# A change to a kernel

A Trainium2 kernel in Tile for eight cores. Each change is traced through the code before it is run; then its result is given, and at the end why.

## The inputs

From the reference program:

~~~python
D_MODEL = 1024
BATCH = 1
SEQ = 256
DEPTH = 2
GRID_W = 64
CTX_LEN = 256
N_MIXERS = 2
HEAD_DIM = 64
N_HEADS = D_MODEL // HEAD_DIM
DECAY_LORA = 64
AAA_LORA = 64
GATE_LORA = 128
CONV_W = 3
N_EXPERTS = 16
N_GROUPS = 4
EXPERTS_PER_GROUP = N_EXPERTS // N_GROUPS
TOP_K = 2
EXPERT_DIM = 512
N_RWKV = (DEPTH + N_MIXERS - 1) // N_MIXERS
N_SCONV = DEPTH // N_MIXERS
RMS_EPS = 1e-6
GN_EPS = 64e-5
L2_EPS = 1e-12
kernel_name = 'hybrid_rwkv7_shortconv_grouped_moe_prefix_dit'
_drawn_inputs = setup_float32
def setup_float32(seed: int = 0) -> dict:
    key = jax.random.key(0)
    ks = iter(jax.random.split(key, 48))
    def nrm(shape, scale):
        return scale * jax.random.normal(next(ks), shape, jnp.float32)
    def uni(shape, lo, hi):
        return jax.random.uniform(next(ks), shape, jnp.float32, lo, hi)
    d, na, nb = D_MODEL, N_RWKV, N_SCONV
    inv = d ** -0.5
    return {
        'x': nrm((BATCH, SEQ, d), 1.0),
        'c': nrm((BATCH, d), 1.0),
        'ctx': nrm((BATCH, CTX_LEN, d), 1.0),
        'c_ctx': nrm((d,), 1.0),
        'ada_w': nrm((DEPTH, d, 6 * d), 0.5 * inv),
        'ada_b': nrm((DEPTH, 6 * d), 0.01),
        'norm_g': 1.0 + nrm((DEPTH, 2, d), 0.02),
        'rw_mu': uni((na, 6, d), 0.0, 1.0),
        'rw_w_rkv': nrm((na, 3, d, d), inv),
        'rw_w0': uni((na, 2, d), -6.0, -1.0),
        'rw_w1': nrm((na, 2, d, DECAY_LORA), inv),
        'rw_w2': nrm((na, 2, DECAY_LORA, d), 0.1 * DECAY_LORA ** -0.5),
        'rw_a0': nrm((na, 2, d), 0.1),
        'rw_a1': nrm((na, 2, d, AAA_LORA), inv),
        'rw_a2': nrm((na, 2, AAA_LORA, d), 0.5 * AAA_LORA ** -0.5),
        'rw_g1': nrm((na, d, GATE_LORA), inv),
        'rw_g2': nrm((na, GATE_LORA, d), GATE_LORA ** -0.5),
        'rw_k_k': 0.85 + nrm((na, d), 0.05),
        'rw_k_a': 1.0 + nrm((na, d), 0.05),
        'rw_r_k': nrm((na, N_HEADS, HEAD_DIM), 0.1),
        'rw_gn_w': 1.0 + nrm((na, d), 0.02),
        'rw_gn_b': nrm((na, d), 0.01),
        'rw_w_o': nrm((na, d, d), inv),
        'sc_w_in': nrm((nb, d, 3 * d), inv),
        'sc_conv': nrm((nb, CONV_W, d), CONV_W ** -0.5),
        'sc_w_out': nrm((nb, d, d), inv),
        'router_w': nrm((d, N_EXPERTS), inv),
        'router_b': nrm((N_EXPERTS,), 0.01),
        'moe_w_gate': nrm((DEPTH, N_EXPERTS, d, EXPERT_DIM), inv),
        'moe_w_up': nrm((DEPTH, N_EXPERTS, d, EXPERT_DIM), inv),
        'moe_w_down': nrm((DEPTH, N_EXPERTS, EXPERT_DIM, d), EXPERT_DIM ** -0.5),
        'final_g': 1.0 + nrm((d,), 0.02),
    }
def setup_float32(seed=0):
    import zlib
    import numpy as np
    out = dict(_drawn_inputs(seed))
    spreads = {}
    factors = {'rw_w1': 8.0,
     'rw_w2': 4.591,
     'rw_r_k': 3.033,
     'rw_gn_w': 11.347,
     'rw_gn_b': 40.907,
     'final_g': 23.84}
    for name, (base, spread) in spreads.items():
        noise = np.random.default_rng([zlib.crc32(name.encode()), seed]).standard_normal(out[name].shape)
        drawn = base * np.exp(spread * noise) if base else spread * noise
        out[name] = __import__('jax').numpy.asarray(drawn.astype(out[name].dtype))
    for name, factor in factors.items():
        out[name] = (out[name] * factor).astype(out[name].dtype)
    return out
def setup_inputs():
    return {k: jnp.asarray(v).astype(jnp.bfloat16) for k, v in setup_float32(0).items()}
~~~

## The kernel

This version passes the check below. Parts that the changes do not touch are left out, as marked.

~~~python
import math
import numpy as np
import ml_dtypes
import concourse.bass as bass
from concourse import mybir
from concourse.kernels.custom_comms.mesh import (
    tile_mesh_allgather_device,
    tile_mesh_alltoall_device,
)
BF = mybir.dt.bfloat16
HF = mybir.dt.float16
F32 = mybir.dt.float32
I32 = mybir.dt.int32
A = mybir.AluOpType
AF = mybir.ActivationFunctionType
AX = mybir.AxisListType
X8 = ("core_a", "core_b", "hbm")
GROUPS = [list(range(8))]
# ... lines 19 to 59 left out
def bc(ap, n):
    return ap.to_broadcast(list(ap.shape[:-1]) + [n])
def kernel(tc, ins, outs):
    nc = tc.nc
    V, S, T, PO, SY = nc.vector, nc.scalar, nc.tensor, nc.gpsimd, nc.sync
    pid = nc.partition_id()
    out = outs[0]
    cdram = nc.inline_tensor(_consts(), name="cbf")
    idf_d = nc.inline_tensor(np.eye(128, dtype=np.float32), name="idf")
# ... lines 69 to 71 left out
    with tc.sbuf_pool(name="keep", bufs=1) as kp, tc.psum_pool(name="ps", bufs=8) as pp:
        def ps(dt=F32, n=512):
            t = pp.tile([128, n], dt, name="ps", tag="ps")
            return t
# ... lines 76 to 80 left out
        rp = rw_cm.__enter__()
# ... lines 82 to 89 left out
        S.dma_start(out=v0[0:8, :], in_=kview(ins["c"][:, :]))
        S.dma_start(out=v0[8:16, :], in_=ins["c_ctx"][:].rearrange("(k p) -> k p", p=128))
        ada0 = xp.tile([128, 8, 256], BF, name="ada0")
        xt = xp.tile([128, 4, 1024], BF, name="xt")
        SY.dma_start(out=xt[:, 0:2, :], in_=ins["x"][0].rearrange("(t p) d -> p t d", p=128))
        SY.dma_start(out=xt[:, 2:4, :], in_=ins["ctx"][0].rearrange("(t p) d -> p t d", p=128))
        SY.dma_start(out=cb[:], in_=cdram[:, :])
        SY.dma_start(out=ada0[:], in_=ins["ada_w"][0].rearrange("(k p) n -> p k n", p=128)[:, :, bass.ds(pid * 256, 256)])
        v2 = kp.tile([96, 128], BF, name="v2")
        S.dma_start(out=v2[:], in_=ins["ada_b"][:, :].rearrange("l (t p) -> (l t) p", p=128))
        v1 = kp.tile([80, 128], BF, name="v1")
        S.dma_start(out=v1[0:32, :], in_=ins["norm_g"][:, :, :].rearrange("a b (k p) -> (a b k) p", p=128))
        S.dma_start(out=v1[32:80, :], in_=kview(ins["rw_mu"][0]))
# ... lines 103 to 121 left out
        ident = cb[:, 0:128]
# ... lines 123 to 144 left out
        sqd = kp.tile([128, 1], F32, name="sqd")
        halfb = kp.tile([128, 1], F32, name="halfb")
        PO.memset(halfb[:], -0.5)
        ones = kp.tile([128, 128], BF, name="ones")
        PO.memset(ones[:], 1.0)
        identh = kp.tile([128, 128], HF, name="identh")
# ... lines 151 to 155 left out
        S.activation(th[:], p0[:, 0:16], AF.Tanh, scale=0.5)
# ... lines 157 to 160 left out
        mods = kp.tile([128, 96], F32, name="mods")
        mods_c = kp.tile([128, 16], F32, name="mods_c")
        hown = kp.tile([128, 8, 32], F32, name="hown")
        G1 = kp.tile([128, 8, 2], F32, name="G1")
        def newton_rsqrt(pool, x, shape, nm):
            y = pool.tile(shape, F32, name=f"nr_y{nm}")
            t = pool.tile(shape, F32, name=f"nr_t{nm}")
            V.tensor_scalar(y[:].bitcast(I32), x.bitcast(I32), -0.5, float(0x5F3759DF), A.mult, A.add)
            for _ in range(2):
                V.scalar_tensor_tensor(t[:], x, -0.5, y[:], A.mult, A.mult)
                V.tensor_tensor(t[:], t[:], y[:], A.mult)
                V.scalar_tensor_tensor(y[:], t[:], 1.5, y[:], A.add, A.mult)
            return y
        win = kp.tile([128, 8, 3, 128], BF, name="win")
        wo = kp.tile([128, 8, 1024], BF, name="wo")
        mw = {}
        MOE_NAMES = ("moe_w_gate", "moe_w_up", "moe_w_down")
        def moe_tiles(pool, l):
            for e in range(2):
                for nm in MOE_NAMES:
                    W = ins[nm][l, e]
                    mw[(l, e, nm)] = pool.tile([128, W.shape[0] // 128, W.shape[1]], BF, name=f"{nm}{l}{e}")
        def load_moe(l, es=(0, 1), names=MOE_NAMES):
# ... lines 184 to 190 stand in the diff
            pm = ps()
            for t in range(2):
                for k in range(8):
                    T.matmul(pm[:, t * 2:t * 2 + 2], lhsT=ada0[:, k, t * 128:(t + 1) * 128], rhs=scT[:, k, :], start=(k == 0), stop=(k == 7))
            mine0 = kp.tile([128, 4], F32, name="mine0")
            S.activation(mine0[:], pm[:, 0:4], AF.Copy)
            ev0 = kp.tile([128, 8, 4], F32, name="ev0")
            tile_mesh_allgather_device(tc, ev0[:], mine0[:], "R p f -> S p R f", replica_groups=GROUPS)
            p0 = ps(BF, 1024)
            T.transpose(p0[:, 0:96], v2[:], cb[0:96, 0:96])
            S.activation(adab[:], p0[:, 0:96], AF.Copy)
            p0 = ps(BF, 1024)
            T.transpose(p0[:, 0:80], v1[:], cb[0:80, 0:80])
            S.activation(vt[:, 0:80], p0[:, 0:80], AF.Copy)
# ... lines 205 to 207 left out
            PO.tensor_scalar(muh[:], mu, 0.5, None, A.mult)
            muF = kp.tile([128, 48], HF, name="muF")
            PO.tensor_copy(muF[:], mu)
            PO.tensor_scalar(mu1[:], mu, -1.0, 1.0, A.mult, A.add)
# ... lines 212 to 214 left out
            rkv = ep.tile([128, 3, 8, 128], BF, name="rkv")
            for t_ in (w1[:, 0, 0, 0:1], w1[:, 0, 1, 0:1], a1[:, 0, 0, 0:1], a1[:, 0, 1, 0:1], g1[:, 0, 0:1], rkv[:, 0, 0, 0:1], rkv[:, 1, 0, 0:1], rkv[:, 2, 0, 0:1]):
                PO.tensor_copy(t_, ev0[:, 0, 0:1])
            for d in range(2):
                SY.dma_start(out=w1[:, :, d, :], in_=ins["rw_w1"][0, d].rearrange("(k p) n -> p k n", p=128))
            for d in range(2):
                SY.dma_start(out=a1[:, :, d, :], in_=ins["rw_a1"][0, d].rearrange("(k p) n -> p k n", p=128))
            SY.dma_start(out=g1[:], in_=ins["rw_g1"][0].rearrange("(k p) n -> p k n", p=128))
# ... lines 223 to 229 stand in the diff
            SY.dma_start(out=idf[:], in_=idf_d[:, :])
            a2 = rp.tile([128, 128], BF, name="a2")
            SY.dma_start(out=a2[:], in_=ins["rw_a2"][0].rearrange("a r n -> (a r) n"))
            g2 = rp.tile([128, 128], BF, name="g2")
            SY.dma_start(out=g2[:], in_=ins["rw_g2"][0])
            ssq = kp.tile([128, 4], F32, name="ssq")
            xh = xp.tile([128, 4, 1024], HF, name="xh")
            for t in (0, 2):
                S.activation(xh[:, t, :], xt[:, t, :], AF.Square, accum_out=ssq[:, t:t + 1])
# ... lines 239 to 241 left out
            rs = newton_rsqrt(kp, ssq[:], [128, 4], "x")
            for t in (0, 1, 2):
                V.tensor_scalar(xh[:, t, :], xt[:, t, :], rs[:, t:t + 1], None, A.mult)
            S.activation(xh[:, 3, :], xt[:, 3, :], AF.Copy, scale=rs[:, 3:4])
            ev0v = ev0[:].rearrange("p r (t c) -> p (r t) c", c=2)
            V.tensor_tensor(mods[:, 0:16], ev0v[:, :, 0], adab[:, 0:16], A.add)
            V.tensor_tensor(mods_c[:], ev0v[:, :, 1], adab[:, 0:16], A.add)
            ng = vt[:, R_ng:R_ng + 32]
            V.scalar_tensor_tensor(G1[:, :, 0], mods[:, 8:16], 1.0, ng[:, 0:8], A.add, A.mult)
# ... lines 251 to 283 left out
            for k in range(8):
                S.activation(sw["k"][0][:, k], rkv[:, 1, k], AF.Copy, scale=mu1[:, 8 + k:9 + k])
# ... lines 286 to 288 left out
            plo = [ps() for _ in range(3)]
            for i, (wt, mi, n) in enumerate(((w1[:].rearrange("p k a b -> p k (a b)"), 3, 64), (a1[:].rearrange("p k a b -> p k (a b)"), 4, 64), (g1[:], 5, 32))):
                xm = ep.tile([128, 8, n], HF, name=f"xm{i}")
                (PO if mi == 5 else V).tensor_tensor(xm[:], xxo[:, :, 0:n], bc(muF[:, mi * 8:mi * 8 + 8].unsqueeze(2), n), A.mult)
                (PO if mi == 5 else V).tensor_tensor(xm[:], xm[:], xno[:, :, 0:n], A.add)
                for k in range(8):
                    T.matmul(plo[i][:, 0:n], lhsT=wt[:, k], rhs=xm[:, k, :], start=(k == 0), stop=(k == 7))
            for k4 in range(2):
                sl = slice(k4 * 4, k4 * 4 + 4)
                V.tensor_tensor(xsl[:, sl], xl[:, sl, :, 0:64], xl[:, sl, :, 2:66], A.add)
            lo = kp.tile([128, 160], HF, name="lo")
            S.activation(lo[:, 0:64], plo[0][:, 0:64], AF.Tanh)
            S.activation(lo[:, 128:160], plo[2][:, 0:32], AF.Tanh, scale=0.5)
            V.tensor_copy(lo[:, 64:128], plo[1][:, 0:64])
            evl = rp.tile([128, 8, 160], HF, name="evl")
            tile_mesh_allgather_device(tc, evl[:], lo[:], "R p f -> S p R f", replica_groups=GROUPS)
            pt = ps(BF, 1024)
            for k in range(8):
                T.transpose(pt[:, k * 32:(k + 1) * 32], xo[:, k * 128:(k + 1) * 128], cb[0:32, 0:32])
            S.activation(hown[:], pt[:, 0:256].rearrange("p (k t) -> p k t", k=8), AF.Copy)
            xp_cm.__exit__(None, None, None)
            moe_tiles(kp, 0)
            rwT = kp.tile([128, 8, 16], BF, name="rwT")
            for t_ in [rwT[:, 0, 0:1], wo[:, 0, 0:1]] + [mw[(0, e, nm)][:, 0, 0:1] for e in range(2) for nm in MOE_NAMES]:
                PO.tensor_copy(t_, evl[:, 0, 0:1])
            SY.dma_start(out=wo[:], in_=ins["rw_w_o"][0].rearrange("(k p) n -> p k n", p=128))
# ... lines 315 to 323 stand in the diff
            for nm, src, mi in (("k", rkv[:, 1], 1), ("r", rkv[:, 0], 0), ("v", rkv[:, 2], 2)):
                wa, wb = sw[nm]
                for k in range(8):
                    if nm == "r":
                        V.tensor_scalar(wa[:, k], src[:, k], mu1[:, mi * 8 + k:mi * 8 + k + 1], None, A.mult)
                    elif nm == "v":
                        S.activation(wa[:, k], src[:, k], AF.Copy, scale=mu1[:, mi * 8 + k:mi * 8 + k + 1])
                    V.tensor_scalar(wb[:, k], src[:, k], muh[:, mi * 8 + k:mi * 8 + k + 1], None, A.mult)
            def proj(nm, lat, o):
                wa, wb = sw[nm]
# ... lines 334 to 337 left out
            def proj512(nm):
                p = ps()
                proj(nm, True, p[:, 0:256])
                proj(nm, False, p[:, 256:512])
# ... lines 342 to 350 left out
            kT = rp.tile([128, 512], HF, name="kT")
            kkr = rp.tile([128, 512], HF, name="kkr")
            rT = rp.tile([128, 256], HF, name="rT")
            vtk = rp.tile([128, 4, 128], HF, name="vtk")
            gT = rp.tile([128, 256], HF, name="gT")
# ... lines 356 to 424 left out
            S.activation(vT[:], pv[:], AF.Copy)
            pvt = ps(HF, 1024)
            for j in range(4):
                T.transpose(pvt[:, j * 128:(j + 1) * 128], vT[:, j * 128:(j + 1) * 128], identh[:])
            S.activation(vtk[:].rearrange("p a b -> p (a b)"), pvt[:, 0:512], AF.Copy)
            st = []
            kdl = []
            for d in range(2):
                ee, en, ei, am, kd, Dc = dec[d]
                al = rp.tile([128, 512], BF, name=f"al{d}")
                V.tensor_tensor(c64(al[:]), c64(kkT[:]), ee, A.mult)
                rt = rp.tile([128, 256], BF, name=f"rt{d}")
                V.tensor_tensor(c64(rt[:]), c64(rT[:]), ei, A.mult)
                E_ = V if d == 0 else PO
                E_.tensor_tensor(am[:], am[:], kkT[:], A.mult)
                bt = rp.tile([128, 512], BF, name=f"bt{d}")
                E_.tensor_tensor(c64(bt[:]), c64(am[:]), en, A.mult)
                E_.tensor_tensor(kd[:], kd[:], kT[:], A.mult)
                kdl.append(kd)
                kt = rp.tile([128, 512], BF, name=f"kt{d}")
                E_.tensor_tensor(c64(kt[:]), c64(kd[:]), en, A.mult)
                st.append((al, rt, bt, kt, Dc))
            e1_cm.__exit__(None, None, None)
            ep_cm.__exit__(None, None, None)
            mp1_cm = tc.sbuf_pool(name="moe1", bufs=1, reuse_waits="tile")
            mp1 = mp1_cm.__enter__()
            moe_tiles(mp1, 1)
            ada_v = [mw[(1, 1, "moe_w_gate")][:], mw[(1, 1, "moe_w_up")][:], mw[(1, 1, "moe_w_down")][:].rearrange("p k (b n) -> p (k b) n", n=256)[:, 0:8, :]]
            SY.dma_start(out=ada_v[0], in_=ins["ada_w"][0].rearrange("(k p) n -> p k n", p=128)[:, :, bass.ds(pid * 512 + 2048, 512)])
# ... lines 454 to 459 stand in the diff
            u64 = lambda ap: ap.rearrange("p (u t) -> p u t", t=64)
            mb = lambda m, n: m.unsqueeze(1).to_broadcast([128, n, 64])
            started = set()
            pyl_ = []
            def ymm(j, h, hf, lhsT, rhs, last):
                key = hf
                if not pyl_:
                    pyl_.append(pp.tile([128, 512], F32, name="pyl", tag="ps"))
                T.matmul(pyl_[0][hs_(hf), (j * 2 + h) * 64:(j * 2 + h + 1) * 64], lhsT=lhsT, rhs=rhs, start=key not in started, stop=last, skip_group_check=True)
                started.add(key)
            res = [None, None]
            krs = [None, None]
            def chunk_dir(d):
# ... lines 473 to 480 left out
                def tok(*pairs):
                    for src, dst in pairs:
                        pt = ps(BF, 1024)
                        for j in range(4):
                            T.transpose(pt[:, j * 128:(j + 1) * 128], src[:, j * 128:(j + 1) * 128], ident)
                        S.activation(dst[:, :, 0:64].rearrange("p (h j) c -> p j h c", h=2), pt[:, 0:512].rearrange("p (j h c) -> p j h c", j=4, h=2), AF.Copy)
# ... lines 487 to 580 left out
                for lv, Lx in ((4, L), (5, L2)):
                    p3 = ps()
# ... lines 583 to 603 left out
                for j in range(4):
                    for kind in range(4):
                        for h in range(2):
                            for hf in range(2):
                                o, u = hs_(hf), h * 4 + j
                                js, js2 = slice(j * 64, j * 64 + 64), slice(256 + j * 64, 320 + j * 64)
                                if kind == 0:
                                    T.matmul(pMH[hf][hs_(h), js], lhsT=PQ[o, u, 0:64], rhs=btk[o, u, :], start=(j == 0), stop=False, skip_group_check=True)
# ... lines 612 to 617 left out
                                elif j < 2:
                                    T.matmul(pR[hf][hs_(h), js], lhsT=PQ[o, u, 0:64], rhs=KR[o, h, 4 + j, :], start=True, stop=True)
                MT = lc.tile([128, 4, 2, 64], BF, name=f"MT{d}")
                RT = lc.tile([128, 2, 2, 64], HF, name=f"RT{d}")
                for hf in range(2):
                    S.activation(MT[:, :, hf, :], u64(pMH[hf][:, 0:256]), AF.Copy)
                    V.tensor_copy(RT[:, :, hf, :], u64(pR[hf][:, 0:128]))
                yield
                res[d] = (MT, pMH, RT, Dc, KR, PQ)
                yield
            gens = [chunk_dir(0), chunk_dir(1)]
            rnd = 0
            while gens:
                rnd += 1
                if rnd == 11:
                    bz = rp.tile([128, 256], HF, name="bz")
                    PO.tensor_copy(bz[:, 0:1], krs[1][:, 1, 0, 0:1])
# ... lines 635 to 642 stand in the diff
                if rnd == 14:
                    pbz = ps()
                    for j in range(2):
                        T.matmul(pbz[:, j * 2:j * 2 + 2], lhsT=bz[:, j * 128:(j + 1) * 128], rhs=hsel, start=True, stop=True)
                    bonus = rp.tile([128, 4], F32, name="bonus")
                    S.activation(bonus[:], pbz[:, 0:4], AF.Copy)
                for g_ in list(gens):
# ... lines 650 to 657 left out
            def local(w):
                j, h = w // 2, w % 2
                u = h * 4 + j
                for d in range(2):
                    KR, PQ = res[d][4:6]
# ... lines 663 to 669 left out
            def modv(t):
                src, col = ada_v[t // 4], t % 4
                for k in range(8):
                    T.matmul(pm[:, t:t + 1], lhsT=src[:, k, col * 128:(col + 1) * 128], rhs=scT[:, k, 0:1], start=(k == 0), stop=(k == 7))
# ... lines 674 to 713 left out
            S.activation(mineb[:], pm[:, 0:10], AF.Copy)
            tile_mesh_allgather_device(tc, evb[:], mineb[:], "R p f -> S p R f", replica_groups=GROUPS)
# ... lines 716 to 722 left out
            S.activation(rr_[:], mv[:, :, 1], AF.Sqrt, bias=epsg[:])
            V.tensor_tensor(ysb[:], ysb[:], bc(mv[:, :, 0:1], 64), A.subtract)
            V.reciprocal(rr_[:], rr_[:])
            yn = lc.tile([128, 4, 64], HF, name="yn")
            for j in range(2):
                V.tensor_tensor(yn[:, 2 * j:2 * j + 2, :], ysb[:, 2 * j:2 * j + 2, :], bc(rr_[:, 2 * j:2 * j + 2].unsqueeze(2), 64), A.mult)
            ygf = lc.tile([128, 256], HF, name="ygf")
            for j in range(2):
                pt = ps(HF, 1024)
# ... lines 732 to 738 stand in the diff
            V.tensor_tensor(mods[:, 48:96].rearrange("p (r t) -> p r t", t=6), evb[:, :, 4:10], adab[:, 48:96].rearrange("p (r t) -> p r t", t=6), A.add)
            GG = kp.tile([128, 3, 8], F32, name="GG")
            ng = vt[:, R_ng:R_ng + 32]
            for i, (sc, g_) in enumerate(((32, 8), (56, 16), (80, 24))):
                V.tensor_scalar(GG[:, i, :], mods[:, sc:sc + 8], 1.0, None, A.add)
                V.tensor_tensor(GG[:, i, :], GG[:, i, :], ng[:, g_:g_ + 8], A.mult)
            SH = (24, 48, 72)
            wout = qp.tile([128, 8, 1024], BF, name="wout")
# ... lines 747 to 754 stand in the diff
                    for k in range(k0, k1):
                        T.matmul(self.pn[:, 0:32], lhsT=ones[:], rhs=self.sq[:, k, :], start=(k == 0), stop=(k == 7))
                    if self.gi is not None:
                        V.tensor_tensor(self.t0[:, k0:k1, :], hown[:, k0:k1, :], bc(GG[:, self.gi, k0:k1].unsqueeze(2), 32), A.mult)
                def rstd(self):
                    v_ = qb.tile([128, 32], F32, name="nv_")
                    S.activation(v_[:], self.pn[:, 0:32], AF.Sqrt, scale=1.0 / 1024, bias=epsn[:])
                    V.reciprocal(v_[:], v_[:])
                    return v_
                def gather(self, nw=9):
# ... lines 765 to 796 stand in the diff
                    g_ = qb.tile([128, n, 4, 4], F32, name=f"rk_g{nm}")
                    e_ = qb.tile([128, n, 4, 4], F32, name=f"rk_e{nm}")
                    V.tensor_tensor(g_[:], vi, vj, A.is_gt)
                    V.tensor_tensor(e_[:], vi, vj, A.is_equal)
                    V.tensor_tensor(e_[:], e_[:], tri[:].rearrange("p (a b) -> p a b", a=4).unsqueeze(1).to_broadcast([128, n, 4, 4]), A.mult)
                    V.tensor_tensor(g_[:], g_[:], e_[:], A.add)
# ... lines 803 to 896 stand in the diff
                    po = ps()
                    for n in (2 * n4, 2 * n4 + 1):
                        for k in range(8):
                            T.matmul(po[:, (n % 2) * 32:(n % 2) * 32 + 32], lhsT=w[:, k, n * 128:(n + 1) * 128], rhs=al[:, k, :], start=(k == 0), stop=(k == 7))
                    for n in (2 * n4, 2 * n4 + 1):
                        V.scalar_tensor_tensor(hown[:, n, :], po[:, (n % 2) * 32:(n % 2) * 32 + 32], mods[:, gt + n:gt + n + 1], hown[:, n, :], A.mult, A.add)
                for k0 in (0, 4, 6):
                    norm.piece(k0, 4 if k0 == 0 else k0 + 2)
            nm_ = Norm(0)
            def late(x):
                for s_ in range(3):
# ... lines 908 to 955 stand in the diff
~~~

## The check

Each version is built for the chip and then run in the instruction-level simulator with its race detector on. The run must end, and the outputs must be finite and agree with the reference within bounds. A version can fail by a data race, a semaphore race, a deadlock, NaN or inf, wrong values, a read of memory that it has not written, or a refusal by the build. The simulator fills memory that was never written with NaN and refuses most reads of bytes that still belong to an earlier tile. Tile gives a tile its slot at its first write; tiles of one tag take their slots in the order in which the code first writes them, while other ready work may be reordered; a deadlock over slots is found when the kernel is built.

## Change 1, to the kernel above

~~~diff
--- before.py
+++ after.py
@@ -184,7 +184,7 @@
             for e in es:
                 for nm in names:
                     SY.dma_start(out=mw[(l, e, nm)][:], in_=ins[nm][l, e].rearrange("(k p) n -> p k n", p=128))
-        yg = kp.tile([128, 256], HF, name="yg")
+        yg = kp.tile([128, 8, 2, 16], HF, name="yg")
         evb = kp.tile([128, 8, 10], F32, name="evb")
         mineb = kp.tile([128, 10], F32, name="mineb")
         if True:
@@ -223,7 +223,8 @@
             for i in (1, 0, 2):
                 SY.dma_start(out=rkv[:, i], in_=ins["rw_w_rkv"][0, i].rearrange("(k p) n -> p k n", p=128))
             xo = xp.tile([32, 1024], BF, name="xo")
-            SY.dma_start(out=xo[:], in_=ins["x"][0][bass.ds(pid * 32, 32), :])
+            for h in range(2):
+                SY.dma_start(out=xo[h * 16:h * 16 + 16, :], in_=ins["x"][0][h * 128:h * 128 + 128, :][bass.ds(pid * 16, 16), :])
             w2 = rp.tile([128, 128], BF, name="w2")
             SY.dma_start(out=w2[:], in_=ins["rw_w2"][0].rearrange("a r n -> (a r) n"))
             idf = kp.tile([128, 128], F32, name="idf")
@@ -315,9 +316,9 @@
             SY.dma_start(out=rwT[:], in_=ins["router_w"][:, :].rearrange("(k p) e -> p k e", p=128))
             rbB = kp.tile([128, 16], BF, name="rbB")
             SY.dma_start(out=rbB[:], in_=ins["router_b"][:].unsqueeze(0).to_broadcast([128, 16]))
-            fgB = kp.tile([128, 256], BF, name="fgB")
-            for q in range(4):
-                SY.dma_start(out=fgB[32 * q:32 * q + 32, :], in_=ins["final_g"][q * 256:(q + 1) * 256].unsqueeze(0).to_broadcast([32, 256]))
+            fgB = kp.tile([128, 128], BF, name="fgB")
+            for q in range(8):
+                SY.dma_start(out=fgB[16 * q:16 * q + 16, :], in_=ins["final_g"][q * 128:(q + 1) * 128].unsqueeze(0).to_broadcast([16, 128]))
             tri = kp.tile([128, 16], F32, name="tri")
             SY.dma_start(out=tri[:], in_=tri_d[:, :])
             load_moe(0, (0,))
@@ -454,6 +455,7 @@
             for a_, c0, n in ((1, 0, 512), (2, 512, 256)):
                 SY.dma_start(out=ada_v[a_], in_=ins["ada_w"][1].rearrange("(k p) n -> p k n", p=128)[:, :, bass.ds(pid * 768 + c0, n)])
             load_moe(0, (1,))
+            load_moe(1, (0,), MOE_NAMES[:2])
             lc_cm = tc.sbuf_pool(name="chunk", bufs=1, reuse_waits="tile")
             lc = lc_cm.__enter__()
             hs_ = lambda h: slice(h * 64, h * 64 + 64)
@@ -635,8 +637,9 @@
                     PO.tensor_tensor(bz[:], kdl[0][:, 0:256], kdl[1][:, 0:256], A.add)
                     PO.tensor_tensor(bz[:], bz[:], rT[:], A.mult)
                     PO.tensor_scalar(bz[:], bz[:], vt[:, R_rk:R_rk + 1], None, A.mult)
-                    up = rp.tile([128, 4, 66], HF, name="up")
-                    PO.memset(up[:], 0.0)
+                    ups = [rp.tile([128, 2, 66], HF, name=f"up{h}") for h in range(2)]
+                    for h in range(2):
+                        PO.memset(ups[h][:], 0.0)
                     cdg = rp.tile([128, 3, 128], HF, name="cdg")
                     for i in range(3):
                         PO.tensor_scalar(cdg[:, i, :], ident, vt[:, R_cv + i:R_cv + i + 1], None, A.mult)
@@ -732,7 +735,8 @@
                 js = slice(j * 128, (j + 1) * 128)
                 T.transpose(pt[:, 0:128], yn[:, 2 * j:2 * j + 2, :], identh[:])
                 S.activation(ygf[:, js], pt[:, 0:128], AF.Identity, scale=vt[:, R_gw:R_gw + 1], bias=vt[:, R_gb:R_gb + 1])
-                V.tensor_tensor(yg[:, js], ygf[:, js], gT[:, js], A.mult)
+                s16 = lambda ap: ap.rearrange("p (s t) -> p s t", s=8)
+                V.tensor_tensor(yg[:, :, j, :], s16(ygf[:, js]), s16(gT[:, js]), A.mult)
             lc_cm.__exit__(None, None, None)
         with tc.sbuf_pool(name="p2", bufs=1) as qp, tc.sbuf_pool(name="p2b", bufs=2) as qb:
             V.tensor_tensor(mods[:, 16:48].rearrange("p (r t) -> p r t", t=4), evb[:, :, 0:4], adab[:, 16:48].rearrange("p (r t) -> p r t", t=4), A.add)
@@ -747,8 +751,8 @@
             class Norm:
                 def __init__(self, gi=None):
                     self.gi = gi
-                    self.sq = qb.tile([128, 8, 32], BF, name="sq")
-                    self.t0 = qb.tile([128, 8, 32], F32, name="t0")
+                    self.sq = qp.tile([128, 8, 32], BF, name="sq")
+                    self.t0 = qp.tile([128, 8, 32], F32, name="t0")
                     self.pn = ps()
                 def piece(self, k0, k1):
                     S.activation(self.sq[:, k0:k1, :], hown[:, k0:k1, :], AF.Square)
@@ -765,32 +769,31 @@
                     i, t0 = self.gi, self.t0
                     r_ = self.rstd()
                     warm(nw, self.sq[:, 4:8, :], wo[:, 0, 0:512])
-                    mine = qb.tile([128, 8, 32], HF, name="hmine")
+                    mine = qp.tile([128, 8, 32], HF, name="hmine")
                     for E_, k0, k1 in ((V, 0, 5), (PO, 5, 8)):
                         n = k1 - k0
                         E_.tensor_tensor(t0[:, k0:k1, :], t0[:, k0:k1, :], r_[:].unsqueeze(1).to_broadcast([128, n, 32]), A.mult)
                         E_.tensor_tensor(mine[:, k0:k1, :], t0[:, k0:k1, :], bc(mods[:, SH[i] + k0:SH[i] + k1].unsqueeze(2), 32), A.add)
-                    ev = qb.tile([128, 8, 256], HF, name="ev")
+                    ev = qp.tile([128, 8, 256], HF, name="ev")
                     tile_mesh_allgather_device(tc, ev[:], mine[:].rearrange("p k t -> p (k t)"), "R p f -> S p R f", replica_groups=GROUPS)
                     return [ev[:, :, k * 32:(k + 1) * 32] for k in range(8)]
             def router_logits(hn):
                 pl = ps()
                 for k in range(8):
-                    T.matmul(pl[0:16, 0:256], lhsT=rwT[:, k, :], rhs=hn[k], start=(k == 0), stop=(k == 7))
-                lt = qb.tile([16, 256], F32, name="r_lt")
-                S.activation(lt[:], pl[0:16, 0:256], AF.Copy)
+                    T.matmul(pl[0:16, 0:128], lhsT=rwT[:, k, :], rhs=hn[k], start=(k == 0), stop=(k == 7))
+                lt = qb.tile([16, 128], F32, name="r_lt")
+                S.activation(lt[:], pl[0:16, 0:128], AF.Copy)
                 return lt
             def router(lt):
                 pl = ps()
-                for t in range(2):
-                    T.transpose(pl[:, t * 16:t * 16 + 16], lt[:, t * 128:(t + 1) * 128], idf[0:16, 0:16])
-                s = qb.tile([128, 32], F32, name="r_s")
-                V.tensor_scalar(s[:], pl[:, 0:32], -1.0, 80.0, A.mult, A.min)
+                T.transpose(pl[:, 0:16], lt[:], idf[0:16, 0:16])
+                s = qb.tile([128, 16], F32, name="r_s")
+                V.tensor_scalar(s[:], pl[:, 0:16], -1.0, 80.0, A.mult, A.min)
                 S.activation(s[:], s[:], AF.Exp)
                 V.tensor_scalar(s[:], s[:], 1.0, None, A.add)
                 V.reciprocal(s[:], s[:])
-                sel = qb.tile([128, 8, 4], F32, name="r_sel")
-                V.tensor_tensor(sel[:].rearrange("p (t g) e -> p t (g e)", t=2), s[:].rearrange("p (t x) -> p t x", t=2), rbB[:].unsqueeze(1).to_broadcast([128, 2, 16]), A.add)
+                sel = qb.tile([128, 4, 4], F32, name="r_sel")
+                V.tensor_tensor(sel[:].rearrange("p g e -> p (g e)"), s[:], rbB[:], A.add)
                 def ranks(v, n, nm):
                     vi = v.unsqueeze(2).to_broadcast([128, n, 4, 4])
                     vj = bc(v.unsqueeze(3), 4)
@@ -803,94 +806,172 @@
                     rk = qb.tile([128, n, 4], F32, name=f"rk_r{nm}")
                     V.tensor_reduce(rk[:], g_[:], AX.X, A.add)
                     return rk
-                rk = ranks(sel[:], 8, "e")
-                m2 = qb.tile([128, 8, 4], F32, name="r_m2")
+                rk = ranks(sel[:], 4, "e")
+                m2 = qb.tile([128, 4, 4], F32, name="r_m2")
                 V.tensor_scalar(m2[:], rk[:], 1.5, None, A.is_lt)
-                sm = qb.tile([128, 8, 4], F32, name="r_sm")
+                sm = qb.tile([128, 4, 4], F32, name="r_sm")
                 V.tensor_tensor(sm[:], sel[:], m2[:], A.mult)
-                gs = qb.tile([128, 2, 4], F32, name="r_gs")
-                V.tensor_reduce(gs[:].rearrange("p t g -> p (t g)"), sm[:], AX.X, A.add)
-                rg = ranks(gs[:], 2, "g")
+                gs = qb.tile([128, 1, 4], F32, name="r_gs")
+                V.tensor_reduce(gs[:, 0, :], sm[:], AX.X, A.add)
+                rg = ranks(gs[:], 1, "g")
                 V.tensor_scalar(rg[:], rg[:], 0.5, None, A.is_lt)
-                V.tensor_tensor(m2[:], m2[:], bc(rg[:].rearrange("p t g -> p (t g)").unsqueeze(2), 4), A.mult)
-                gate = qb.tile([128, 2, 16], F32, name="r_gate")
-                V.tensor_tensor(gate[:].rearrange("p t x -> p (t x)"), m2[:].rearrange("p g e -> p (g e)"), s[:], A.mult)
-                den = qb.tile([128, 2], F32, name="r_den")
+                V.tensor_tensor(m2[:], m2[:], bc(rg[:, 0, :].unsqueeze(2), 4), A.mult)
+                gate = qb.tile([128, 16], F32, name="r_gate")
+                den = qb.tile([128, 1], F32, name="r_den")
+                V.tensor_tensor(gate[:], m2[:].rearrange("p g e -> p (g e)"), s[:], A.mult)
                 V.tensor_reduce(den[:], gate[:], AX.X, A.add)
                 V.reciprocal(den[:], den[:])
-                cw = qb.tile([128, 2, 2], HF, name="r_cw")
-                for t in range(2):
-                    V.tensor_scalar(cw[:, t, :], gate[:, t, bass.ds(pid * 2, 2)], den[:, t:t + 1], 0.5, A.mult, A.mult)
+                cw = qb.tile([128, 2], HF, name="r_cw")
+                V.tensor_scalar(cw[:], gate[:, bass.ds(pid * 2, 2)], den[:], 0.5, A.mult, A.mult)
                 return cw
             def spread(cw):
                 pcb = ps()
                 for e in range(2):
-                    for t in range(2):
-                        T.matmul(pcb[:, e * 256 + t * 128:e * 256 + (t + 1) * 128], lhsT=cw[:, t, e:e + 1].to_broadcast([128, 128]), rhs=ident, start=True, stop=True)
-                cwb = qb.tile([128, 2, 256], HF, name="cwb")
-                V.tensor_copy(cwb[:].rearrange("p a b -> p (a b)"), pcb[:])
+                    T.matmul(pcb[:, e * 128:(e + 1) * 128], lhsT=cw[:, e:e + 1].to_broadcast([128, 128]), rhs=ident, start=True, stop=True)
+                cwb = qb.tile([128, 2, 128], HF, name="cwb")
+                V.tensor_copy(cwb[:].rearrange("p a b -> p (a b)"), pcb[:, 0:256])
                 return cwb
-            he = qp.tile([128, 8, 256], HF, name="he")
-            parts = [qp.tile([128, 8, n, 32], HF, name=f"part{n}") for n in (6, 2)]
-            recvs = [qp.tile([128, 8, n * 32], HF, name=f"rec{n}") for n in (6, 2)]
-            def moe(l, hn, norm):
-                lt = cw = cwb = None
-                pend = []
-                for e in range(2):
-                    wg, wu = mw[(l, e, "moe_w_gate")], mw[(l, e, "moe_w_up")]
-                    for m in range(4):
-                        pgu = ps()
-                        for k in range(8):
-                            T.matmul(pgu[:, 0:256], lhsT=wg[:, k, m * 128:(m + 1) * 128], rhs=hn[k], start=(k == 0), stop=(k == 7))
-                        for k in range(8):
-                            T.matmul(pgu[:, 256:512], lhsT=wu[:, k, m * 128:(m + 1) * 128], rhs=hn[k], start=(k == 0), stop=(k == 7))
-                        if e == 0 and m == 0:
-                            lt = router_logits(hn)
-                        if e == 0 and m == 1:
-                            cw = router(lt)
-                        tt = qb.tile([128, 256], F32, name="tt")
-                        S.activation(tt[:], pgu[:, 0:256], AF.Tanh, scale=0.5)
-                        V.scalar_tensor_tensor(tt[:], tt[:], 1.0, pgu[:, 0:256], A.add, A.mult)
-                        if cwb is None:
-                            V.tensor_tensor(he[:, e * 4 + m, :], tt[:], pgu[:, 256:512], A.mult)
-                            pend.append(m)
-                        else:
-                            V.tensor_tensor(tt[:], tt[:], pgu[:, 256:512], A.mult)
-                            V.tensor_tensor(he[:, e * 4 + m, :], tt[:], cwb[:, e, :], A.mult)
-                        if e == 1 and m == 1:
-                            cwb = spread(cw)
-                            V.tensor_tensor(he[:, 4:6, :], he[:, 4:6, :], cwb[:, 1:2, :].to_broadcast([128, 2, 256]), A.mult)
-                            V.tensor_tensor(he[:, 0:4, :], he[:, 0:4, :], cwb[:, 0:1, :].to_broadcast([128, 4, 256]), A.mult)
-                S.activation(sqd[:], he[:, 7, 0:1], AF.Square)
-                S.activation(sqd[:], sqd[:], AF.Sqrt)
+            hs = [qp.tile([128, 8, 16], F32, name=f"hs{h}") for h in range(2)]
+            hes = [qp.tile([128, 8, 128], HF, name=f"he{h}") for h in range(2)]
+            cws = {}
+            def gate_up(l, h, hn, e):
+                wg, wu = mw[(l, e, "moe_w_gate")], mw[(l, e, "moe_w_up")]
+                he = hes[h]
+                for mp in range(2):
+                    pgu = ps()
+                    for gu, w in ((0, wg), (1, wu)):
+                        for m in (0, 1):
+                            c0 = gu * 256 + m * 128
+                            m0 = (2 * mp + m) * 128
+                            for k in range(8):
+                                T.matmul(pgu[:, c0:c0 + 128], lhsT=w[:, k, m0:m0 + 128], rhs=hn[k], start=(k == 0), stop=(k == 7))
+                    if e == 0 and mp == 0:
+                        cws[h] = router_logits(hn)
+                    tt = qb.tile([128, 256], F32, name="tt")
+                    S.activation(tt[:], pgu[:, 0:256], AF.Tanh, scale=0.5)
+                    V.scalar_tensor_tensor(tt[:], tt[:], 1.0, pgu[:, 0:256], A.add, A.mult)
+                    hv = he[:, e * 4 + 2 * mp:e * 4 + 2 * mp + 2, :]
+                    V.tensor_tensor(hv.rearrange("p a b -> p (a b)"), tt[:], pgu[:, 256:512], A.mult)
+                    if e == 0 and mp == 1:
+                        cws[h] = router(cws[h])
+                    if e == 1 and mp == 0:
+                        cws[h] = spread(cws[h])
+                        V.tensor_tensor(he[:, 0:4, :], he[:, 0:4, :], cws[h][:, 0:1, :].to_broadcast([128, 4, 128]), A.mult)
+                    if e == 1:
+                        V.tensor_tensor(hv, hv, cws[h][:, 1:2, :].to_broadcast([128, 2, 128]), A.mult)
+            def down(l, h, groups=((0, 8),)):
                 gt2 = 40 + 48 * l
                 recs = []
-                for k0, k1 in ((0, 6), (6, 8)):
-                    nk_ = k1 - k0
-                    part = parts[k0 // 6]
+                for k0, k1 in groups:
+                    n_ = k1 - k0
+                    part = (qb if n_ == 8 else qp).tile([128, 8, n_, 16], HF, name=f"part{n_}")
                     for n in range(k0, k1):
                         po = ps()
                         for i in range(8):
                             wd = mw[(l, i // 4, "moe_w_down")]
-                            T.matmul(po[:, 0:256], lhsT=wd[:, i % 4, n * 128:(n + 1) * 128], rhs=he[:, i, :], start=(i == 0), stop=(i == 7))
-                        src = po[:, 0:256].rearrange("p (s t) -> p s t", s=8)
+                            T.matmul(po[:, 0:128], lhsT=wd[:, i % 4, n * 128:(n + 1) * 128], rhs=hes[h][:, i, :], start=(i == 0), stop=(i == 7))
+                        src = po[:, 0:128].rearrange("p (s t) -> p s t", s=8)
                         if n % 2 == 0:
                             S.activation(part[:, :, n - k0, :], src, AF.Copy, scale=mods[:, gt2 + n:gt2 + n + 1])
                         else:
                             V.tensor_scalar(part[:, :, n - k0, :], src, mods[:, gt2 + n:gt2 + n + 1], None, A.mult)
-                    rec = recvs[k0 // 6]
+                    rec = (qb if n_ == 8 else qp).tile([128, 8, n_ * 16], HF, name=f"rec{n_}")
                     tile_mesh_alltoall_device(tc, rec[:], part[:].rearrange("p s n t -> p s (n t)"), replica_groups=GROUPS)
                     recs.append((k0, k1, rec))
+                return recs
+            class HNorm:
+                def __init__(self, h):
+                    self.h = h
+                    self.sq = qb.tile([128, 8, 16], BF, name="hsq")
+                    self.pn = ps()
+                def piece(self, k0, k1):
+                    S.activation(self.sq[:, k0:k1, :], hs[self.h][:, k0:k1, :], AF.Square)
+                    for k in range(k0, k1):
+                        T.matmul(self.pn[:, 0:16], lhsT=ones[:], rhs=self.sq[:, k, :], start=(k == 0), stop=(k == 7))
+                def rstd(self):
+                    v_ = qb.tile([128, 16], F32, name="hnv")
+                    V.tensor_scalar(v_[:], self.pn[:, 0:16], 1.0 / 1024, 1e-6, A.mult, A.add)
+                    return newton_rsqrt(qb, v_[:], [128, 16], "h")
+                def gather(self, gi):
+                    t0 = qb.tile([128, 8, 16], F32, name="ht0")
+                    V.tensor_tensor(t0[:], hs[self.h][:], bc(GG[:, gi, :].unsqueeze(2), 16), A.mult)
+                    r_ = self.rstd()
+                    mine = qb.tile([128, 8, 16], HF, name="hmine2")
+                    V.tensor_tensor(t0[:], t0[:], r_[:].unsqueeze(1).to_broadcast([128, 8, 16]), A.mult)
+                    V.tensor_tensor(mine[:], t0[:], bc(mods[:, SH[gi]:SH[gi] + 8].unsqueeze(2), 16), A.add)
+                    ev = qb.tile([128, 8, 128], HF, name="hev")
+                    tile_mesh_allgather_device(tc, ev[:], mine[:].rearrange("p k t -> p (k t)"), "R p f -> S p R f", replica_groups=GROUPS)
+                    return [ev[:, :, k * 16:(k + 1) * 16] for k in range(8)]
+            def post(h, recs, first):
+                nm = HNorm(h)
                 for k0, k1, rec in recs:
-                    nk_ = k1 - k0
+                    n_ = k1 - k0
                     pr = ps()
                     for r in range(8):
-                        T.matmul(pr[:, 0:nk_ * 32], lhsT=identh[:], rhs=rec[:, r, :], start=(r == 0), stop=(r == 7))
-                    V.tensor_tensor(hown[:, k0:k1, :], pr[:, 0:nk_ * 32].rearrange("p (k t) -> p k t", k=nk_), hown[:, k0:k1, :], A.add)
-                    norm.piece(k0, k1)
+                        T.matmul(pr[:, 0:n_ * 16], lhsT=identh[:], rhs=rec[:, r, :], start=(r == 0), stop=(r == 7))
+                    res = hown[:, k0:k1, h * 16:h * 16 + 16] if first else hs[h][:, k0:k1, :]
+                    V.tensor_tensor(hs[h][:, k0:k1, :], pr[:, 0:n_ * 16].rearrange("p (k t) -> p k t", k=n_), res, A.add)
+                    nm.piece(k0, k1)
+                return nm
+            def conv(h, hn):
+                p3 = [ps() for _ in range(3)]
+                for s_ in (0, 2, 1):
+                    for k in range(8):
+                        T.matmul(p3[s_][:, 0:128], lhsT=win[:, k, s_, :], rhs=hn[k], start=(k == 0), stop=(k == 7))
+                bg = qp.tile([128, 128], F32, name="bg")
+                S.activation(bg[:], p3[0][:, 0:128], AF.Copy)
+                xin = qp.tile([128, 128], F32, name="xin")
+                S.activation(xin[:], p3[2][:, 0:128], AF.Copy)
+                r2 = lambda ap: ap.rearrange("p (a b) -> p a b", a=2)
+                up = ups[h]
+                V.tensor_tensor(up[:, :, 1:65], r2(p3[1][:, 0:128]), r2(xin[:]), A.mult)
+                pcv = ps()
+                for i in range(3):
+                    T.matmul(pcv[:, 0:128], lhsT=cdg[:, i, :], rhs=up[:, :, i:i + 64], start=(i == 0), stop=(i == 2))
+                cz = qb.tile([128, 128], HF, name="cz")
+                V.tensor_tensor(cz[:], pcv[:, 0:128], bg[:], A.mult)
+                al = qb.tile([128, 8, 16], HF, name="hal")
+                tile_mesh_alltoall_device(tc, al[:], cz[:].rearrange("p (s t) -> p s t", s=8), replica_groups=GROUPS)
+                return al
+            def conv_out(h, al):
+                po = [ps() for _ in range(2)]
+                tmp = qb.tile([128, 8, 16], F32, name="htmp")
+                nm = HNorm(h)
+                for q in range(2):
+                    k4 = slice(q * 4, q * 4 + 4)
+                    for n in range(q * 4, q * 4 + 4):
+                        c0 = (n % 4) * 16
+                        for k in range(8):
+                            T.matmul(po[q][:, c0:c0 + 16], lhsT=wout[:, k, n * 128:(n + 1) * 128], rhs=al[:, k, :], start=(k == 0), stop=(k == 7))
+                    V.tensor_tensor(tmp[:, k4, :], po[q][:, 0:64].rearrange("p (k t) -> p k t", k=4), bc(mods[:, 64 + q * 4:68 + q * 4].unsqueeze(2), 16), A.mult)
+                    V.tensor_tensor(hs[h][:, k4, :], tmp[:, k4, :], hs[h][:, k4, :], A.add)
+                for q in range(2):
+                    nm.piece(q * 4, q * 4 + 4)
+                return nm
+            def final(h, nm):
+                r_ = nm.rstd()
+                yf = qb.tile([128, 8, 16], HF, name="yf")
+                V.tensor_tensor(yf[:], hs[h][:], r_[:].unsqueeze(1).to_broadcast([128, 8, 16]), A.mult)
+                pt = ps(HF, 1024)
+                for q in range(4):
+                    T.transpose(pt[32 * q:32 * q + 32, 0:128], yf[:, 2 * q:2 * q + 2, :].rearrange("p k t -> p (k t)"), identh[:])
+                om = qb.tile([128, 128], BF, name="om")
+                V.tensor_tensor(om[:], pt[:, 0:128], fgB[:], A.mult)
+                oa = qp.tile([128, 8, 128], BF, name="oa")
+                tile_mesh_allgather_device(tc, oa[:], om[:], "R p f -> S p R f", replica_groups=GROUPS)
+                ov = out[0][h * 128:h * 128 + 128, :].rearrange("(r t) d -> t r d", t=16)
+                for q in range(8):
+                    (SY, S)[q % 2].dma_start(out=ov[:, :, q * 128:(q + 1) * 128], in_=oa[16 * q:16 * q + 16, :, :])
+            def load_after(x, items):
+                for t_, src in items:
+                    PO.tensor_copy(t_[:, 0, 0:1], x)
+                for t_, src in items:
+                    SY.dma_start(out=t_, in_=src)
+            def moe_item(l, e, nm):
+                return mw[(l, e, nm)][:], ins[nm][l, e].rearrange("(k p) n -> p k n", p=128)
             def outproj(src, w, gt, norm, late=None):
-                al = qb.tile([128, 8, 32], HF, name="al")
-                tile_mesh_alltoall_device(tc, al[:], src.rearrange("p (s t) -> p s t", s=8), replica_groups=GROUPS)
+                al = qp.tile([128, 8, 32], HF, name="al")
+                tile_mesh_alltoall_device(tc, al[:], src, replica_groups=GROUPS)
                 if late:
                     late(al[:, 0, 0:1])
                 for n4 in range(4):
@@ -908,48 +989,33 @@
                     PO.tensor_copy(win[:, 0, s_, 0:1], x)
                 for s_ in range(3):
                     SY.dma_start(out=win[:, :, s_, :], in_=ins["sc_w_in"][0].rearrange("(k p) n -> p k n", p=128)[:, :, bass.ds(pid * 128 + s_ * 1024, 128)])
-            outproj(yg[:], wo, 16, nm_, late)
-            hn = nm_.gather()
-            for t_ in [mw[(1, 0, nm)][:, 0, 0:1] for nm in MOE_NAMES] + [mw[(1, 1, nm)][:, 0, 0:1] for nm in MOE_NAMES[:2]] + [wout[:, 0, 0:1]]:
-                PO.tensor_copy(t_, hn[0][:, 0, 0:1])
-            load_moe(1, (0,))
-            load_moe(1, (1,), MOE_NAMES[:2])
-            SY.dma_start(out=wout[:], in_=ins["sc_w_out"][0].rearrange("(k p) n -> p k n", p=128))
-            nm_ = Norm(1)
-            moe(0, hn, nm_)
-            hn = nm_.gather(10)
-            PO.tensor_copy(mw[(1, 1, MOE_NAMES[2])][:, 0, 0:1], hn[0][:, 0, 0:1])
-            load_moe(1, (1,), MOE_NAMES[2:])
-            p3 = [ps() for _ in range(3)]
-            for s_ in (0, 2, 1):
-                for k in range(8):
-                    T.matmul(p3[s_][:, 0:256], lhsT=win[:, k, s_, :], rhs=hn[k], start=(k == 0), stop=(k == 7))
-            bg = qp.tile([128, 256], F32, name="bg")
-            S.activation(bg[:], p3[0][:, 0:256], AF.Copy)
-            xin = qp.tile([128, 256], F32, name="xin")
-            S.activation(xin[:], p3[2][:, 0:256], AF.Copy)
-            r4 = lambda ap: ap.rearrange("p (a b) -> p a b", a=4)
-            V.tensor_tensor(up[:, :, 1:65], r4(p3[1][:, 0:256]), r4(xin[:]), A.mult)
-            pcv = ps()
-            for i in range(3):
-                T.matmul(pcv[:, 0:256], lhsT=cdg[:, i, :], rhs=up[:, :, i:i + 64], start=(i == 0), stop=(i == 2))
-            cz = qp.tile([128, 256], HF, name="cz")
-            V.tensor_tensor(cz[:], pcv[:, 0:256], bg[:], A.mult)
-            nm_ = Norm(2)
-            outproj(cz[:], wout, 64, nm_)
-            nf = Norm()
-            moe(1, nm_.gather(), nf)
-            r_ = nf.rstd()
-            yf = qp.tile([128, 8, 32], HF, name="yf")
-            V.tensor_tensor(yf[:], hown[:], r_[:].unsqueeze(1).to_broadcast([128, 8, 32]), A.mult)
-            pt = ps(HF, 1024)
-            for k in range(8):
-                T.transpose(pt[(k // 2) * 32:(k // 2) * 32 + 32, (k % 2) * 128:(k % 2) * 128 + 128], yf[:, k, :], identh[:])
-            om = qp.tile([128, 256], BF, name="om")
-            V.tensor_tensor(om[:], pt[:, 0:256], fgB[:], A.mult)
-            oa = qp.tile([128, 8, 256], BF, name="oa")
-            tile_mesh_allgather_device(tc, oa[:], om[:], "R p f -> S p R f", replica_groups=GROUPS)
-            for q in range(4):
-                (SY, S)[q % 2].dma_start(out=out[0].rearrange("(r t) d -> t r d", t=32)[:, :, q * 256:(q + 1) * 256], in_=oa[32 * q:32 * q + 32, :, :])
+            outproj(yg[:].rearrange("p s h t -> p s (h t)"), wo, 16, nm_, late)
+            ev = nm_.gather()
+            hn = [[ap[:, :, h * 16:h * 16 + 16] for ap in ev] for h in range(2)]
+            GATE, UP, DOWN = MOE_NAMES
+            load_after(ev[0][:, 0, 0:1], [(wout[:], ins["sc_w_out"][0].rearrange("(k p) n -> p k n", p=128)), moe_item(1, 1, GATE)])
+            gate_up(0, 0, hn[0], 0)
+            gate_up(0, 0, hn[0], 1)
+            rec0 = down(0, 0)
+            load_after(rec0[0][2][:, 0, 0:1], [moe_item(1, 1, UP)])
+            gate_up(0, 1, hn[1], 0)
+            hn0 = post(0, rec0, True).gather(1)
+            load_after(hn0[0][:, 0, 0:1], [moe_item(1, 0, DOWN)])
+            gate_up(0, 1, hn[1], 1)
+            al0 = conv(0, hn0)
+            load_after(al0[:, 0, 0:1], [moe_item(1, 1, DOWN)])
+            rec1 = down(0, 1)
+            hn0 = conv_out(0, al0).gather(2)
+            gate_up(1, 0, hn0, 0)
+            hn1 = post(1, rec1, True).gather(1)
+            al1 = conv(1, hn1)
+            gate_up(1, 0, hn0, 1)
+            rec0 = down(1, 0)
+            hn1 = conv_out(1, al1).gather(2)
+            gate_up(1, 1, hn1, 0)
+            final(0, post(0, rec0, False))
+            gate_up(1, 1, hn1, 1)
+            rec1 = down(1, 1, ((0, 6), (6, 8)))
+            final(1, post(1, rec1, False))
         mp1_cm.__exit__(None, None, None)
         rw_cm.__exit__(None, None, None)
~~~

### Trace

1. Hunks, in order.
- `yg` becomes `[128, 8, 2, 16]`, still 512 bytes.
- `xo` is filled by two DMAs of 16 rows.
- `fgB` becomes `[128, 128]`, filled by eight DMAs.
- Gate and up weights of (1, 0) load before the chunk pool opens.
- `up` becomes `ups[0..1]`, each `[128, 2, 66]`.
- `yg` is written per half, indices (s, j, t).
- `Norm` tiles `sq`, `t0`, `hmine` and `ev` move from `qb` to `qp`.
- The router works on 128 tokens.
- `moe` is split into `gate_up`, `down` and `post`. `HNorm`, `conv`, `conv_out`, `final` and `load_after` are added.
- `outproj` takes a 3-D source, and the tail interleaves the two halves.

2. Token order. Which token does column c of `hown` hold? `xo[h*16 + t]` comes from row `h*128 + pid*16 + t`, so column h*16+t is that token. For pid 3, column 0 is token 48 and column 16 is token 176. `yg[:, s, j, t]` takes `s16(ygf[:, js])`, which is token j*128 + s*16 + t, so destination s=3, j=1, t=0 is token 176. Flattening to `(h t)` gives 32 columns in the order of `hown`. The residual add matches.

3. First gather. `ev` slices have shape `[128, 8, 32]`, and `ap[:, :, h*16:h*16+16]` selects half h with order (r, t), that is half token r*16+t. The later `HNorm.gather` yields `ev[:, :, k*16:(k+1)*16]` with the same order. The return path, `po[:, 0:128]` as `p (s t)`, sends token s*16+t to core s. The two directions agree.

4. Router. `lt` is `[16, 128]`, and its transpose fills `pl[:, 0:16]`. `sel` is `[128, 4, 4]`, `ranks(sel, 4)` gives `[128, 4, 4]`, and `gs[:, 0, :]` receives a reduction to 4 values. `ranks(gs, 1)` broadcasts `[128, 1, 1, 4]` and `[128, 1, 4, 1]` to `[128, 1, 4, 4]`. The tags `rk_ge`, `rk_ee`, `rk_gg` and `rk_eg` stay distinct. `den` is `[128, 1]` and serves as the pointer scalar. `cw` takes columns pid*2 and pid*2+1, times 0.5. The spread puts expert e at columns e*128 of one bank.

5. `gate_up`. With mp=0, gate m=0 lands in columns 0..127, m=1 in 128..255, and up in 256..511. Four groups share a bank. Does a later `start` spoil an earlier one? The Trainium skill, on PSUM, says `first_mm` clears bits and leaves data, and each group ends before the next begins. Scaling by e: at e=1, mp=0, he[0:4] is multiplied by weight 0 and he[4:6] by weight 1; at mp=1, he[6:8] gets weight 1. Each slice is scaled exactly once. Every Vector instruction here has at most one PSUM tensor.

6. `down` reads `hes[h][:, i, :]` with i//4 the expert. In layer 1 the last call uses groups (0,6) and (6,8): part6 and rec6, then part2 and rec2, each made once in `qp`. In `post`, `pr` receives n_*16 columns (128, 96 or 32), and the pieces cover k=0..7 once, with start at 0 and stop at 7.

7. Two-slot tags. `hev` is made four times: #1 for conv(0), #2 for layer 1 half 0, #3 for conv(1), #4 for layer 1 half 1. Is #2 still read when #4 is written? Its last reader is `gate_up(1, 0, hn0, 1)`, which precedes `conv_out(1, al1).gather(2)`. #3 needs the slot of #1, whose last reader is `conv(0, hn0)`, also earlier. `rec8` is made three times, and #1 is finished in `post(0, rec0, True)` before #2. #2 is finished in `post(1, rec1, True)` before #3. `hal` is made twice. `cw` of half 0 is spread before that of half 1 is made. No slot cycle appears.

8. PSUM slots. `HNorm.pn` gets its slot at the first `piece`, after `pr` or after both `po` tiles. The worst cluster is `conv` with three plus `pcv`, or `conv_out` with two plus `pn`, well below eight. Every `pn` is read by `rstd` immediately afterwards, so no bank is held across a dependency on a later one.

9. Weights. (1,0) gate and up go into tiles distinct from `ada_v`, which views the three (1,1) tiles. GATE of (1,1) is overwritten after `ev`, UP after `rec0` and DOWN after `al0`. The readers are in `modv`, earlier in the code, so Tile orders those writes behind them. (1,0) DOWN loads after `hn0`, before `down(1, 0)`. `wout` loads before `conv_out(0, al0)`. `win` loads in `late`. All six layer 1 tiles are therefore written before being read. Each `load_after` source is a received buffer, and no collective that produces it comes later in the code.

10. Convolution. A half is two grid rows of 64. `up[:, :, 1:65]` takes the product, and columns 0 and 65 keep the memset zero. Each `ups[h]` has its own memset, so the borders of both exist. `cz` as `p (s t)` is the source, and `al` gives `[128, 8, 16]` by sending core, which is the feature block k, as `wout[:, k, ...]` needs. The gate columns are 64..71, matching the old `outproj(cz, wout, 64)`.

11. `HNorm.rstd` computes pn/1024 + 1e-6, then `newton_rsqrt` with two iterations, as used for `ssq`. The bit trick is on F32 tiles from `qb`, named `nr_yh` and `nr_th`. The relative error is near 5e-6, far below fp16 rounding. `Norm(0)` with `GG[:, 0]` is unchanged, and `gather(1)` and `gather(2)` use shifts 48 and 72.

12. Output. The transpose of `yf[:, 2q:2q+2, :]` has 32 rows (k, t), placed at partition 32q, so partition 16*(2q+k)+t holds feature block 2q+k. `fgB[16*q:16*q+16]` holds `final_g` block q. `ov` is `[16, 8, 1024]`, and the DMA copies `[16, 8, 128]` from partitions 16q. Starts at 16 occur only on DMAs, while TensorE writes start at 0, 32, 64 and 96. Every output row and column is written once.

13. `oa` has one slot and is gathered twice, so a peer's second send could land while the first is being stored. The collective's ready signal guards a destination, and Tile makes it depend on the two queues' reads. The library body is not printed. The old single-slot `recvs` had the same need, but the printed lines alone do not prove the handshake.

14. Space in the p2 pools. Before: qp 36352 and two times 12032, total 60416 bytes. After: qp is 16384 + 6144 + 1024 + 4096 + 512 + 4096 + 1024 + 2048 = 35328, and qb is about 12224 twice, total 59776. `fgB` shrinks by 256 and `ups` adds at most 32. The total does not grow.

15. Removed lines. `sqd` activations only warmed a table, and nothing printed reads `sqd`. `he`, `parts` and `recvs` have no readers left. Whether omitted lines touch `yg` or `up` under their old shapes cannot be seen.

16. Weighing. No fault was found. The riskiest access is the reuse of received buffers across more collectives in flight. The code order of the last reader before each new gather closes it locally, and the ready signals have to close it across cores. The forecast is a pass.

Verdict before the run: it passes the check (chance of passing: 80 in 100).

### Result

The version passed the check.

## Why change 1 passed

A near version was refused by the build:

~~~text
ValueError: Not enough space for pool "p2b" with 50.875 kb per partition, max_allocated=0 in MemoryType.SB. There was 38.3125 kb per partition left
Pool allocated at kernel.py:826
~~~

From that version to this one:

~~~diff
--- before.py
+++ after.py
@@ -752,6 +752,6 @@
                 def __init__(self, gi=None):
                     self.gi = gi
-                    self.sq = qb.tile([128, 8, 32], BF, name="sq")
-                    self.t0 = qb.tile([128, 8, 32], F32, name="t0")
+                    self.sq = qp.tile([128, 8, 32], BF, name="sq")
+                    self.t0 = qp.tile([128, 8, 32], F32, name="t0")
                     self.pn = ps()
                 def piece(self, k0, k1):
@@ -770,10 +770,10 @@
                     r_ = self.rstd()
                     warm(nw, self.sq[:, 4:8, :], wo[:, 0, 0:512])
-                    mine = qb.tile([128, 8, 32], HF, name="hmine")
+                    mine = qp.tile([128, 8, 32], HF, name="hmine")
                     for E_, k0, k1 in ((V, 0, 5), (PO, 5, 8)):
                         n = k1 - k0
                         E_.tensor_tensor(t0[:, k0:k1, :], t0[:, k0:k1, :], r_[:].unsqueeze(1).to_broadcast([128, n, 32]), A.mult)
                         E_.tensor_tensor(mine[:, k0:k1, :], t0[:, k0:k1, :], bc(mods[:, SH[i] + k0:SH[i] + k1].unsqueeze(2), 32), A.add)
-                    ev = qb.tile([128, 8, 256], HF, name="ev")
+                    ev = qp.tile([128, 8, 256], HF, name="ev")
                     tile_mesh_allgather_device(tc, ev[:], mine[:].rearrange("p k t -> p (k t)"), "R p f -> S p R f", replica_groups=GROUPS)
                     return [ev[:, :, k * 32:(k + 1) * 32] for k in range(8)]
@@ -865,5 +865,5 @@
                 for k0, k1 in groups:
                     n_ = k1 - k0
-                    part = qb.tile([128, 8, n_, 16], HF, name=f"part{n_}")
+                    part = (qb if n_ == 8 else qp).tile([128, 8, n_, 16], HF, name=f"part{n_}")
                     for n in range(k0, k1):
                         po = ps()
@@ -876,5 +876,5 @@
                         else:
                             V.tensor_scalar(part[:, :, n - k0, :], src, mods[:, gt2 + n:gt2 + n + 1], None, A.mult)
-                    rec = qb.tile([128, 8, n_ * 16], HF, name=f"rec{n_}")
+                    rec = (qb if n_ == 8 else qp).tile([128, 8, n_ * 16], HF, name=f"rec{n_}")
                     tile_mesh_alltoall_device(tc, rec[:], part[:].rearrange("p s n t -> p s (n t)"), replica_groups=GROUPS)
                     recs.append((k0, k1, rec))
@@ -919,7 +919,7 @@
                     for k in range(8):
                         T.matmul(p3[s_][:, 0:128], lhsT=win[:, k, s_, :], rhs=hn[k], start=(k == 0), stop=(k == 7))
-                bg = qb.tile([128, 128], F32, name="bg")
+                bg = qp.tile([128, 128], F32, name="bg")
                 S.activation(bg[:], p3[0][:, 0:128], AF.Copy)
-                xin = qb.tile([128, 128], F32, name="xin")
+                xin = qp.tile([128, 128], F32, name="xin")
                 S.activation(xin[:], p3[2][:, 0:128], AF.Copy)
                 r2 = lambda ap: ap.rearrange("p (a b) -> p a b", a=2)
@@ -958,5 +958,5 @@
                 om = qb.tile([128, 128], BF, name="om")
                 V.tensor_tensor(om[:], pt[:, 0:128], fgB[:], A.mult)
-                oa = qb.tile([128, 8, 128], BF, name="oa")
+                oa = qp.tile([128, 8, 128], BF, name="oa")
                 tile_mesh_allgather_device(tc, oa[:], om[:], "R p f -> S p R f", replica_groups=GROUPS)
                 ov = out[0][h * 128:h * 128 + 128, :].rearrange("(r t) d -> t r d", t=16)
@@ -971,5 +971,5 @@
                 return mw[(l, e, nm)][:], ins[nm][l, e].rearrange("(k p) n -> p k n", p=128)
             def outproj(src, w, gt, norm, late=None):
-                al = qb.tile([128, 8, 32], HF, name="al")
+                al = qp.tile([128, 8, 32], HF, name="al")
                 tile_mesh_alltoall_device(tc, al[:], src, replica_groups=GROUPS)
                 if late:
~~~

The easiest place to break was SBUF space. The deciding rule comes from the message: a pool must fit in what the earlier pools leave.

The code gives every `qb` tag two buffers (`bufs=2`) and every `qp` tag one. The near version kept `sq`, `t0`, `hmine`, `ev`, the 6- and 2-block `part` and `rec`, `bg`, `xin`, `oa` and `al` in `qb`. They take 13824 bytes per buffer, or 27648 for two. The other `qb` tiles, padded to 32 bytes, take 12224 each, or 24448. The sum is 52096 bytes, exactly the message's 50.875 KiB.

`qp` then held 21504 bytes and 38.3125 KiB were left, so both pools share 60736 bytes. The near version asked for 73600. With lines such as `ev = qp.tile(...)` and `(qb if n_ == 8 else qp).tile(...)`, this version asks for 35328 + 24448 = 59776, which leaves 960.

One buffer is enough. `Norm(0)` is the only `Norm`, `outproj` is called once, and the split `part` and `rec` are made only in the last `down`. `bg`, `xin` and `oa` are made twice, and their first readers precede the second writers in the code. Tile therefore orders the reuse.

The trace in hindsight. The forecast was right. Step 14 decided it: its 35328, 12224 and 59776 bytes, and the earlier 36352, 12032 and 60416, all recount. It closed space by comparison with the passing kernel and never formed the limit; the near run fixes that at 60736 bytes for the two pools, a margin of 960.

One sentence of step 8 is false, without harm: that no PSUM bank is held across a dependency on a later one. In the last `post`, with groups (0, 6) and (6, 8), `nm.piece(0, 6)` writes `pn` before the second `pr` is first written, and `nm.piece(6, 8)` needs the result of that `pr`. `pn` is thus held across a later tile of its tag, which eight slots allow. 

Step 13 rested on the unprinted collective body for reuse of `oa`. Step 15 left open whether omitted lines touch `yg` or `up` in their old shapes. The pass settles both for the simulator; a run on a chip is not run.

To carry over. When a rewrite adds many tiles to a pool with `bufs=2`, add up both pools in bytes, counting each tag times its buffers and padded to 32 bytes. For each tile moved to the single-buffer pool, check that its last reader precedes its next first write.
